# A change to a kernel

A Trainium2 kernel in Tile. Each change is traced through the code before it is run; then its result is given, and at the end why.

## The inputs

From the reference program:

~~~python
D_MODEL = 1024
BATCH = 1
SEQ = 256
DEPTH = 2
GRID_W = 64
CTX_LEN = 256
EPS = 1e-6
ROPE_BASE = 10000.0
ATTN_BLOCK = 128
A_HEADS = 4
A_DK = 128
A_DV = 128
A_WIDTH = A_HEADS * A_DK
HGRN_CHUNK = 16
B_HEADS = 4
B_HALF = 64
B_DV = 2 * B_HALF
B_WIDTH = B_HEADS * B_DV
EVEN_IN = 5 * A_WIDTH + 3 * B_WIDTH
C_HEADS = 16
C_KV_HEADS = 4
C_HEAD_DIM = 64
C_WINDOW = 128
ODD_IN = (C_HEADS + 2 * C_KV_HEADS) * C_HEAD_DIM
N_EXPERTS = 16
N_GROUPS = 4
EXPERTS_PER_GROUP = N_EXPERTS // N_GROUPS
TOP_K = 2
D_EXPERT = 1024
MOE_BLOCK = 128
N_EVEN = (DEPTH + 1) // 2
N_ODD = DEPTH // 2
F32 = jnp.float32
HEAD_DIM = 64
ATT_HEADS = D_MODEL // HEAD_DIM
ATT_WIDTH = ATT_HEADS * HEAD_DIM
ROT_DIM = HEAD_DIM // 4
ROPE_THETA = 500000.0
DILATED_PATTERNS = ((128, 1), (512, 4), (2048, 16))
MAX_REACH = 2048
Q_BLOCK = 128
SSM_WIDTH = D_MODEL // 2
SSM_GROUP = 16
SSM_GROUPS = SSM_WIDTH // SSM_GROUP
SSM_STATE = 64
POOL_WIDTH = 2 * D_MODEL
POOL_WINDOWS = (2, 4, 8, 16)
RMS_EPS = 1e-6
def setup_inputs(seed=0):
    out = dict(first_inputs(seed))
    for name, value in second_inputs(seed + 1).items():
        if name != "x":
            out[name + "_2"] = value
    return out
def setup_inputs(seed=0):
    import zlib
    import numpy as np
    out = dict(_drawn_inputs(seed))
    spreads = {}
    factors = {'hgrn_lb_logits': 8.0,
     'hgrn_onorm_g': 3.212,
     'swa_sink': 8.0,
     'ssm_a_re_2': 200.0,
     'ssm_glu_b_2': 8.0,
     'ssm_a_im_2': 33.768,
     'ssm_log_dt_2': 39.192,
     'ssm_b_re_2': 46.664,
     'ssm_b_im_2': 46.32,
     'ssm_c_re_2': 47.344,
     'ssm_c_im_2': 46.896}
    for name, (base, spread) in spreads.items():
        noise = np.random.default_rng([zlib.crc32(name.encode()), seed]).standard_normal(out[name].shape)
        drawn = base * np.exp(spread * noise) if base else spread * noise
        out[name] = __import__('jax').numpy.asarray(drawn.astype(out[name].dtype))
    for name, factor in factors.items():
        out[name] = (out[name] * factor).astype(out[name].dtype)
    return out
~~~

## The kernel

This version passes the check below. Parts that the changes do not touch are left out, as marked.

~~~python
import itertools
import math
from contextlib import ExitStack
import numpy as np
import concourse.bass as bass
import concourse.tile as tile
from concourse import mybir
from concourse._compat import with_exitstack
from concourse.bass import ds
F32 = mybir.dt.float32
F32R = mybir.dt.float32r
BF16 = mybir.dt.bfloat16
# ... lines 13 to 15 left out
OP = mybir.AluOpType
AX = mybir.AxisListType
P = 128
D = 1024
# ... lines 20 to 37 left out
    same = (i[:, None] // CH) == (i[None, :] // CH)
# ... lines 39 to 77 left out
class Kern:
    NW = 14
    NS = 3
    def __init__(self, ctx, tc, a, out, dbg=None):
# ... lines 82 to 84 left out
        self.R = ctx.enter_context(tc.tile_pool(name="R", bufs=1))
        self.W = ctx.enter_context(tc.tile_pool(name="W", bufs=self.NW))
        self.hl = ctx.enter_context(tc.tile_pool(name="hl", bufs=3))
# ... lines 88 to 92 left out
        on = C.tile([P, P], BF16, name="ones_b")
# ... lines 94 to 107 left out
    def consts(self):
# ... lines 109 to 111 left out
        tmp = self.R.tile([P, D], F32, name="ctmp", tag="big", bufs=5)
        at = 0
# ... lines 114 to 127 left out
    def unit(self, name, dt=F32):
        t = self.W.tile([P, 2048], dt, name=name, tag="w")
        if dt == F32:
            o = LAY["half"][0]
            with self.nc.allow_non_contiguous_dma("small"):
                self.nc.sync.dma_start(t[:, :1], self.a["const"][:, o:o + 1])
        else:
            self.nc.gpsimd.tensor_copy(t[:, :1], self.ident[:, :1])
        return t
# ... lines 137 to 149 left out
    def split(self, v, perm=False):
        nc = self.nc
        k, c = v.shape[1], v.shape[2]
        h = self.hl.tile([P, 1024], F32R, name="wh", tag="wh")[:, :k * c].rearrange("p (k c) -> p k c", k=k)
        l = self.hl.tile([P, 1024], F32R, name="wl", tag="wl")[:, :k * c].rearrange("p (k c) -> p k c", k=k)
# ... lines 155 to 166 left out
    def rows(self, W, K, c0, cn=512, perm=False):
# ... lines 168 to 183 left out
    def feat(self, outs, W, K, c0, x, xs, cn=512, perm=False, chk=False, it=None):
        for k, h, l in it or self.rows(W, K, c0, cn, perm):
            xh, xl = x(k)
            for i, o in enumerate(outs):
                cs = slice(i * P, (i + 1) * P)
                self.mm3(o, h[:, cs], l[:, cs], xh[:, xs], xl[:, xs], k == 0 and not (chk and i % 2), k == K - 1, chk)
    def tokm(self, outs, W, K, c0, x, ts, cn=512, chk=False):
# ... lines 191 to 195 left out
    def rsqrt(self, v, shape):
        nc, wk = self.nc, self.wk
# ... lines 198 to 202 left out
        for _ in range(3):
# ... lines 204 to 211 left out
        nc, wk = self.nc, self.wk
# ... lines 213 to 222 left out
    def rstd_of(self, ss, m, n=D, fac=None):
# ... lines 224 to 226 left out
        if fac is not None:
            for _ in range(2):
                nc.vector.tensor_tensor(v, v, fac, op=OP.mult)
        nc.vector.tensor_scalar(v, v, 1.0 / n, EPS, op0=OP.mult, op1=OP.add)
        return self.rsqrt(v, [P, m])
# ... lines 232 to 241 stand in the diff
        st = ExitStack()
        for i in (self.last_sq, self.last_dg):
            if i is not None:
# ... lines 245 to 260 left out
    def ada_setup(self):
        nc, wk, a = self.nc, self.wk, self.a
# ... lines 263 to 272 left out
        self.md = [self.tc.dram_tile([2, 4, D], F32, name="md%d" % l) for l in range(2)]
# ... lines 274 to 289 left out
        nc, wk, ps = self.nc, self.wk, self.ps
        M = self.C.tile([P, 512], F32, name="M", tag="M", bufs=1)
        ab, gf = self.ada_bias(layer, i, M)
        W = self.a["ada_w"][layer]
# ... lines 294 to 331 left out
    def mod_row(self, layer, r, v, tag, bufs=2, pool=None):
        t = (pool or self.wk).tile([P, D], F32, name="mr", tag=tag, bufs=bufs)
        self.nc.gpsimd.dma_start(t, self.md[layer][r, v:v + 1, :].to_broadcast([P, D]))
# ... lines 335 to 337 left out
    def norm_Ts(self, groups, hT, bank, ahead=None, pool=False, rstd=None):
        nc, wk = self.nc, self.wk
# ... lines 340 to 343 left out
        else:
            rstd = self.rstd_rows([x for g in groups for x in g[0]], D, [hT[1][:, 2 * j:2 * j + 2, sl[i]] for i in range(m) for j in range(4)])
# ... lines 346 to 361 left out
        for q, j in todo:
# ... lines 363 to 365 left out
            _, A, B, _ = groups[j][:4]
# ... lines 367 to 378 left out
    def router_prep(self, layer, NT):
        nc, ps, wk = self.nc, self.ps, self.wk
        nr = (NT + 1) // 2
        self.RG, self.rows2 = [], []
        self.SB = self.C.tile([P, 2, NE], F32, name="SB", tag="SB", bufs=1)
        sp = ps.tile([P, 2, NE], F32, name="sbp", tag="tp", bufs=self.tpb)
        for r in range(nr):
            u = self.W.tile([P, 2, D], F32, name="mrow", tag="w")
            for v in range(2):
                nc.sync.dma_start(u[:, v], self.md[layer][r, v + 1:v + 2, :].to_broadcast([P, D]))
            self.rows2.append(u)
# ... lines 390 to 395 left out
            nc.vector.tensor_reduce(s1, t.rearrange("p k e -> p e k"), axis=AX.X, op=OP.add)
# ... lines 397 to 400 left out
        self.NT = NT
    def router_half(self, c, lp, order):
        nc, ps, wk = self.nc, self.ps, self.wk
        cs = slice(c * 512, (c + 1) * 512)
# ... lines 405 to 407 left out
        for r in order:
            xt = wk.tile([P, 4, 256], F32, name="xrT", tag="g4", bufs=self.g4b)
            for i in range(2):
                X = self.X[2 * r + i]
                tp = ps.tile([P, 4, P], F32, name="tp", tag="tp", bufs=self.tpb)
                for k in range(4):
                    nc.tensor.transpose(tp[:, k, :], X[:, c * 512 + k * P:c * 512 + (k + 1) * P], self.ident)
                nc.scalar.copy(xt[:, :, i * P:(i + 1) * P], tp)
                j = wk.tile([P, 512], F32, name="sq", tag="t2", bufs=self.t2b)
                nc.scalar.activation(j, X[:, cs], AF.Square, accum_out=self.rss[:, 2 * r + i, c:c + 1])
            for j in range(4):
                nc.tensor.matmul(lp[32 * j:32 * j + 32, 256 * r:256 * r + 256], self.RG[r][:, c * 4 + j, :], xt[:, j, :],
# ... lines 420 to 430 stand in the diff
        ls = wk.tile([P, 512], F32, name="ls", tag="t2", bufs=self.t2b)
        nc.vector.tensor_copy(ls[:, :n], lp[:, :n])
        lt = ps.tile([P, 4, P], F32, name="lt", tag="tp", bufs=self.tpb)
        for t in range(NT):
# ... lines 435 to 437 left out
        nc.vector.tensor_scalar(v, v, 1.0 / D, EPS, op0=OP.mult, op1=OP.add)
# ... lines 439 to 442 left out
        nc.vector.tensor_reduce(self.lg, lt[:, :NT, :].rearrange("p t (j e) -> p t e j", j=4)[:, :, :NE, :], axis=AX.X, op=OP.add)
# ... lines 444 to 449 left out
    def layer0(self):
        nc, tc, a = self.nc, self.tc, self.a
        with ExitStack() as st:
# ... lines 453 to 456 left out
            hu = [[self.unit("hT%s%d" % (s, i), F32R) for i in range(2)] for s in "hl"]
            xs = []
            for t in range(4):
                x = self.R.tile([P, D], F32, name="xin", tag="big", bufs=5)
# ... lines 461 to 463 left out
            hk = [[v8(u) for u in p] for p in hu]
# ... lines 465 to 482 left out
            def first():
                nonlocal pre
                for n, _ in enumerate(self.ada_group(0, 0)):
                    if n == 6:
                        pre = itertools.chain([next(pre)], pre)
                HU.extend(v8(self.unit("hu%d" % h)) for h in range(4))
                HU.append(v8(self.unit("vh")))
                S.extend(self.unit("S%d" % d).rearrange("p (n c) -> p n c", n=16) for d in range(2))
# ... lines 491 to 497 left out
            def acc2(tag):
                return [ps.tile([P, 512], F32, name="mm", tag=tag, bufs=4 if tag == "up" else 2) for _ in range(2)]
# ... lines 500 to 512 left out
            Y = [self.R.tile([P, D], F32, name="Y", tag="big", bufs=5) for _ in range(4)]
# ... lines 514 to 518 left out
            def ev_g(t, cs, pm):
                s = wk.tile([P, 256], F32, name="sgg", tag="t2", bufs=self.t2b)
                nc.scalar.activation(s, pm, AF.Sigmoid)
                nc.vector.tensor_tensor(g[t][:, cs], pm, s, op=OP.mult)
# ... lines 523 to 528 left out
            tok_seg(1536, lambda t, cs, pm: nc.vector.tensor_copy(v[:, t, cs], pm))
# ... lines 530 to 543 left out
            tok_seg(3584, lambda t, cs, pm: nc.scalar.copy(va[:, t, cs], pm), "um")
# ... lines 545 to 553 left out
            self.X = []
            W2 = a["even_w_out"][0]
            for t in range(4):
                xt = self.R.tile([P, D], F32, name="xin", tag="big", bufs=5)
                src = a["x"][0] if t < 2 else a["ctx"][0]
                nc.scalar.dma_start(xt, src[(t % 2) * P:(t % 2 + 1) * P, :])
                self.X.append(xt)
            lp = None
            for c in range(2):
                cs = slice(c * 512, (c + 1) * 512)
                o = [ps.tile([P, 512], F32, name="mm", tag="mm" if c and t < 2 else "up", bufs=2 if c and t < 2 else 4) for t in range(4)]
                for k, h, l in self.rows(W2, 8, c * 512):
# ... lines 566 to 569 left out
                    if c == 0 and k == 3:
                        more(100)
                        self.hook = None
                        g1u = self.W.tile([P, 2, D], F32, name="g1", tag="w")
                        for r in range(2):
                            nc.sync.dma_start(g1u[:, r], self.md[0][r, 0:1, :].to_broadcast([P, D]))
# ... lines 576 to 580 left out
                for t in range(4):
                    tt = wk.tile([P, 512], F32, name="tt", tag="t2", bufs=self.t2b)
                    nc.vector.tensor_tensor(tt, o[t], g1[t // 2][:, cs], op=OP.mult)
                    (nc.gpsimd if c and t % 2 else nc.vector).tensor_tensor(self.X[t][:, cs], self.X[t][:, cs], tt, op=OP.add)
# ... lines 585 to 589 left out
        nc, wk = self.nc, self.wk
# ... lines 591 to 600 left out
        nc, wk, a = self.nc, self.wk, self.a
# ... lines 602 to 609 left out
    def hgrn(self, HU, v, Y, S2):
        nc, wk, ps, a = self.nc, self.wk, self.ps, self.a
# ... lines 612 to 633 left out
        for h in range(4):
            o_ps = None
            st = []
            for d in range(2):
# ... lines 638 to 686 left out
                for t in order:
                    cs = range(4) if d == 0 else range(3, -1, -1)
                    for c in cs:
# ... lines 690 to 715 left out
        nc, wk = self.nc, self.wk
        on = self.ong
# ... lines 718 to 720 left out
    def head_norm(self, y, gain, scale):
        nc, wk = self.nc, self.wk
        y3 = y.rearrange("p (h v) -> p h v", v=P)
        sq = wk.tile([P, 4, P], F32, name="hsq", tag="t2", bufs=self.t2b)
        nc.scalar.activation(sq, y3, AF.Square)
        ss = wk.tile([P, 4], F32, name="hss", tag="hss", bufs=2)
        nc.vector.tensor_reduce(ss, sq, axis=AX.X, op=OP.add)
# ... lines 728 to 731 left out
    def diff_attn(self, qT, kT, va, Y, more):
        nc, wk, ps, a = self.nc, self.wk, self.ps, self.a
# ... lines 734 to 739 left out
        nc.vector.tensor_reduce(e, pr, axis=AX.X, op=OP.add)
# ... lines 741 to 747 left out
        for t in range(4):
# ... lines 749 to 752 left out
            for h in range(4):
# ... lines 754 to 758 left out
                for m in range(2):
                    nc.vector.tensor_reduce(nm[:, m:m + 1], sp[m][:, :kn], axis=AX.X, op=OP.max)
# ... lines 761 to 779 left out
    def route(self, NT, CB):
# ... lines 781 to 791 left out
        nc.vector.tensor_reduce(gs,pr,axis=AX.X,op=OP.max)
        gm=w.tile([P,NT],F32,name="gm",tag="gm",bufs=1)
        nc.vector.tensor_reduce(gm,gs,axis=AX.X,op=OP.max)
# ... lines 795 to 797 left out
        nc.vector.tensor_reduce(gm,gs,axis=AX.X,op=OP.max)
# ... lines 799 to 807 left out
        for r in range(2):
            nc.vector.tensor_reduce(gm,sm,axis=AX.X,op=OP.max)
# ... lines 810 to 812 left out
            nc.vector.tensor_reduce(gm,o,axis=AX.X,op=OP.max)
# ... lines 814 to 833 left out
        nc.vector.tensor_reduce(mx,pp[:1,NT,:],axis=AX.X,op=OP.max)
# ... lines 835 to 845 left out
        def weights():
            nc.vector.tensor_reduce(wts,tmp,axis=AX.X,op=OP.add)
# ... lines 848 to 859 left out
        def rows_of(es):
# ... lines 861 to 870 left out
            nc.vector.tensor_reduce(tokf[:,es],ip[:,es,0:2],axis=AX.X,op=OP.add)
            nc.vector.tensor_reduce(wrow[:,es],ip[:,es,2:5],axis=AX.X,op=OP.add)
# ... lines 873 to 880 left out
        nc.vector.tensor_reduce(pl,tm2,axis=AX.X,op=OP.add)
        nc.vector.tensor_tensor(tm2,oh,consts['eid'][:,None,None,:].to_broadcast([P,2,NT,NE]),op=OP.mult)
        ex=w.tile([P,2,NT],F32,name="ex",tag="ex",bufs=1)
        nc.vector.tensor_reduce(ex,tm2,axis=AX.X,op=OP.add)
        inn=w.tile([P,2,NT],F32,name="inn",tag="inn",bufs=1)
        nc.vector.tensor_scalar(inn,pl,float(CB),None,op0=OP.is_lt)
        R=dict(idx=idx,wts=wts,cnt=cnt,mxi=mxi,ex=ex,pl=pl,inn=inn,tokf=tokf,wrow=wrow,oh=oh_)
        if CB==128:
# ... lines 889 to 896 left out
            R.update(dest=dest)
        return R
    def ffn(self, layer, NT, CB, rs, after, side=None):
        nc, tc, a = self.nc, self.tc, self.a
        wg, wu, wd = a["moe_w_gate"][layer], a["moe_w_up"][layer], a["moe_w_down"][layer]
        with ExitStack() as st:
            self.ps = ps = st.enter_context(tc.tile_pool(name="psM%d" % layer, bufs=1, space=bass.MemoryType.PSUM, reuse_waits="tile"))
            self.wk = wk = st.enter_context(tc.tile_pool(name="wkM%d" % layer, bufs=1, reuse_waits="tile"))
# ... lines 905 to 911 stand in the diff
                yd = tc.dram_tile([(NE - self.NS) * CB + 1, D], F32, name="yd%d" % layer)
                z = wk.tile([1, D], F32, name="zrow", tag="yg", bufs=self.ygb)
                nc.vector.memset(z, 0.0)
                nc.gpsimd.dma_start(yd[(NE - self.NS) * CB:, :], z)
# ... lines 916 to 931 stand in the diff
                    nc.scalar.copy(b[1], h)
                    self.last_p = e.tensor_tensor(b[2], h, b[1], op=OP.subtract).ins
                    self.hb.append(b)
            tc.keep_in_program_order(nc.scalar.preload_act_table_set("silu_and_others"))
            R = self.route(NT, CB)
            g2u = self.W.tile([P, 2, D], F32, name="g2", tag="w")
            g2 = {}
            for i, r in enumerate(sorted(set(rs))):
                nc.sync.dma_start(g2u[:, i], self.md[layer][r, 3:4, :].to_broadcast([P, D]))
# ... lines 941 to 948 left out
                nc.vector.tensor_tensor(xs[t], xs[t], f, op=OP.add)
            def add_ps(t, c, o, n):
                if big:
                    if n % 2 == 0:
# ... lines 953 to 959 stand in the diff
                self.squares(t, c, big)
            if not big:
                nc.gpsimd.tensor_tensor(self.fpg, self.fpg, self.preg[:, 0], op=OP.mult)
            self.nss = self.C.tile([P, 4, 2], F32, name="nss", tag="rss", bufs=1)
            over = lambda: self.overflow(NT, CB, wg, wu, wd, h2d, R, self.K, add1)
            if big:
                self.run_moe(NT, wg, wu, wd, h2d, yd, R, add, add_ps, over, after)
            else:
                self.run_small(NT, wg, wu, wd, R, add_ps, over, after, side)
    def preload(self, layer, n):
        self.pre = [self.wload(self.a["moe_w_gate"][layer][0], 2 * i, 2, 0, D) for i in range(n)]
    def gather(self, CB, h2d, idx, e, slot=0):
        nc, w, ps, ident = self.nc, self.wk, self.ps, self.ident
        if CB == 128:
            u = self.xu[slot % 2]
            xh, xl = u[:, 0], u[:, 1]
            xg = w.tile([P, D], F32, name="xg", tag="xg", bufs=1)
            nc.gpsimd.indirect_dma_start(out=xg[:], out_offset=None, in_=h2d[:, :], in_offset=bass.IndirectOffsetOnAxis(ap=idx[:, e:e + 1], axis=0))
            for q in range(2):
                tp = ps.tile([P, 4, P], F32, name="tp", tag="tp", bufs=self.tpb)
                for c in range(4):
                    nc.tensor.transpose(tp[:, c, :], xg[:, (q * 4 + c) * P:(q * 4 + c + 1) * P], ident)
# ... lines 982 to 988 stand in the diff
            nc.tensor.transpose(tp[:, c, :], xg[:, c * P:(c + 1) * P], ident)
        nc.vector.tensor_copy(xT.rearrange("p (h c) s -> p c h s", h=2), tp.rearrange("p c (h s) -> p c h s", h=2))
        return xT
    def mm(self, CB, out, x, load, mid=None):
        nc = self.nc
        for k0 in range(0, 8, 2):
# ... lines 995 to 997 left out
            for k in range(k0, k0 + 2):
                if CB == 128:
                    h, l = self.split(v[:, k - k0:k - k0 + 1])
                    for f in range(2):
                        cs = slice(f * 512, (f + 1) * 512)
                        self.mm3(out[:, f], x[0][:, k], x[1][:, k], h[:, 0, cs], l[:, 0, cs], k == 0, k == 7)
# ... lines 1004 to 1007 left out
    def gate(self, CB, xT, lg, mid=None):
        nc, w, ps = self.nc, self.wk, self.ps
        shp = [P, 2, 512] if CB == 128 else [P, 512]
        G = ps.tile(shp, F32, name="G", tag="G", bufs=1)
        self.mm(CB, G, xT, lg, mid)
        s = w.tile(shp, F32, name="s", tag="s", bufs=1 if CB == 128 else 2)
# ... lines 1014 to 1019 left out
    def up(self, CB, s, xT, lu):
        nc, ps = self.nc, self.ps
        U = ps.tile([P, 2, 512] if CB == 128 else [P, 512], F32, name="U", tag="U", bufs=1)
        self.mm(CB, U, xT, lu)
# ... lines 1024 to 1028 left out
    def gu(self, CB, xT, lg, lu):
        s = self.gate(CB, xT, lg)
        self.up(CB, s, xT, lu)
        return s
    def hidden_T(self, CB, s):
        nc, w, ps, ident = self.nc, self.wk, self.ps, self.ident
        if CB == 128:
            hT = (self.hu[:, 0], self.hu[:, 1])
# ... lines 1037 to 1041 left out
        else:
            hT = w.tile([P, 8, CB], F32, name="hTe", tag="hTe", bufs=2)
# ... lines 1044 to 1048 left out
    def down(self, CB, s, ld, store, wr=None, hT=None):
        nc, w, ps = self.nc, self.wk, self.ps
        hT = hT or self.hidden_T(CB, s)
        shp = [P, 2, 512] if CB == 128 else [P, 512]
        Y = ps.tile(shp, F32, name="Y", tag="Y", bufs=1)
# ... lines 1054 to 1060 stand in the diff
        elif CB == 128:
            nc.vector.tensor_copy(y[:, 0], Y[:, 0])
            nc.scalar.copy(y[:, 1], Y[:, 1])
        else:
            nc.vector.tensor_copy(y, Y)
        store(y)
    def run_moe(self, NT, wg, wu, wd, h2d, yd, R, add, add_ps, over, after):
        nc, tc, w, ps, CB = self.nc, self.tc, self.wk, self.ps, P
        ld = lambda W: (lambda k: self.pre.pop(0) if self.pre else self.wload(W, k, 2, 0, D))
        order = list(range(2, NT)) + [0, 1]
        n0 = NE - self.NS
        ohT, ys = [], []
        def onehot(i):
            for t in range(NT):
                f = w.tile([P, 1], F32, name="tokt", tag="tokt", bufs=2)
                nc.vector.tensor_scalar(f, R["tokf"][:, n0 + i:n0 + i + 1], -float(P * t), None, op0=OP.add)
                nc.vector.tensor_scalar(ohT[0][:, i * NT + t], self.K["iota"], f, None, op0=OP.is_equal)
        def parts(i, c, Y):
            wr = R["wrow"][:, n0 + i:n0 + i + 1]
# ... lines 1080 to 1095 left out
        xT = self.gather(CB, h2d, R["idx"], 0, 0)
        s = self.gate(CB, xT, ld(wg[0]))
        for e in range(NE - 1):
            xn = self.gather(CB, h2d, R["idx"], e + 1, e + 1)
            self.up(CB, s, xT, ld(wu[e]))
            if e == NE // 2:
                self.late = [self.last_l, self.last_h, self.last_m, self.last_dma]
            xT = xn
            hT = []
            old = s
            s = self.gate(CB, xT, ld(wg[e + 1]), lambda: hT.extend(self.hidden_T(CB, old)))
            if e < n0:
                self.down(CB, None, ld(wd[e]), lambda y: nc.gpsimd.dma_start(yd[e * CB:e * CB + CB, :], y.rearrange("p h c -> p (h c)")),
                          R["wrow"][:, e:e + 1], hT)
            else:
                if e == n0:
                    got = [self.fetch(order[0], R, yd)]
                    for i, t in enumerate(order):
                        if i + 1 < NT:
                            got.append(self.fetch(order[i + 1], R, yd))
                        add(t, got[i])
                    ohT.append(self.W.tile([P, 16, P], F32R, name="ohT", tag="w"))
# ... lines 1118 to 1123 left out
        self.up(CB, s, xT, ld(wu[e]))
# ... lines 1125 to 1131 left out
        for c in range(2):
            cs = slice(c * 512, (c + 1) * 512)
            for i, v in enumerate(vs):
                h, l = self.split(v[:, :, cs])
# ... lines 1136 to 1143 left out
    def run_small(self, NT, wg, wu, wd, R, add_ps, over, after, side=None):
        nc, w, ps, CB = self.nc, self.wk, self.ps, 64
        ld = lambda W: (lambda k: self.pre.pop(0) if self.pre else self.wload(W, k, 2, 0, D))
        acc = [[ps.tile([P, 512], F32, name="acc", tag="acc", bufs=2 * NT) for _ in range(2)] for _ in range(NT)]
        tokt = w.tile([P, NT, NE], F32, name="tokt", tag="tokt", bufs=1)
        for t in range(NT):
            nc.vector.tensor_scalar(tokt[:, t], R["tokf"], -float(P * t), None, op0=OP.add)
        def rows(e):
            tp = ps.tile([P, 8, CB], F32, name="xp", tag="tp", bufs=self.tpb)
            for k in range(8):
                for i in range(3):
                    for t in range(NT):
                        nc.tensor.matmul(tp[:, k, :], self.hb[t][i][:, k * P:(k + 1) * P], R["oh"][:, t, e, :CB],
                                         start=(i == 0 and t == 0), stop=(i == 2 and t == NT - 1))
            xT = w.tile([P, 8, CB], F32, name="xT", tag="xT", bufs=2)
            self.last_v = nc.vector.tensor_copy(xT, tp).ins
            return xT
        def sums(e, Y):
# ... lines 1162 to 1169 stand in the diff
            def f():
                for y in (yh, yl):
                    for t in range(NT):
                        for c in range(2):
                            r = slice(64 * c, 64 * c + 64)
                            nc.tensor.matmul(acc[t][c], ohT[r, t], y[r], start=(e == 0 and y is yh), stop=(e == NE - 1 and y is yl))
            return f
        xT = rows(0)
        s = self.gate(CB, xT, ld(wg[0]))
        pend = None
        for e in range(NE):
# ... lines 1181 to 1186 left out
            self.up(CB, s, xT, ld(wu[e]))
# ... lines 1188 to 1191 left out
            for _ in range(2):
# ... lines 1193 to 1201 left out
            xT = xn
# ... lines 1203 to 1212 left out
    def overflow(self, NT, CB, wg, wu, wd, h2d, R, consts, add):
        nc,w,tc=self.nc,self.wk,self.tc
        CO=NT*P-CB; nb=CO//CB
        with ExitStack() as late:
            for i in self.late:
                late.enter_context(tc.issue_after(i))
# ... lines 1219 to 1230 stand in the diff
            zi=w.tile([P,NE*CO//P],I32,name="zi",tag="zi",bufs=1)
            nc.vector.memset(zi,0)
            nc.sync.dma_start(tabo.rearrange("(p c) one -> p (c one)",p=P),zi)
            tok=w.tile([P,4],I32,name="tok",tag="tok",bufs=1)
            nc.gpsimd.iota(tok,pattern=[[P,4]],base=0,channel_multiplier=1)
            o=w.tile([P,2,NT],F32,name="dof",tag="dof",bufs=1)
            nc.vector.scalar_tensor_tensor(o,R['ex'],float(CO),R['pl'],op0=OP.mult,op1=OP.add)
            nc.vector.scalar_tensor_tensor(o,R['inn'],float(BIG),o,op0=OP.mult,op1=OP.add)
            do=w.tile([P,2,NT],I32,name="do",tag="do",bufs=1)
            nc.vector.tensor_scalar(do,o,-float(CB),None,op0=OP.add)
            for r in range(2):
# ... lines 1242 to 1248 stand in the diff
                    with tc.If(creg>(b+1)*CB):
                        self.block(CB,CO,e,b,wg,wu,wd,h2d,ydo,tabo,consts)
# ... lines 1251 to 1257 stand in the diff
                        f=y
                        nc.vector.tensor_scalar(f,y,R['wts'][:,r,t:t+1],None,op0=OP.mult)
                    else:
                        nc.vector.scalar_tensor_tensor(f,y,R['wts'][:,r,t:t+1],f,op0=OP.mult,op1=OP.add)
# ... lines 1262 to 1264 left out
    def block(self, CB, CO, e, b, wg, wu, wd, h2d, yd, tab, consts):
# ... lines 1266 to 1274 left out
        def ld(W):
            V = W.rearrange("e (k p) c -> e p k c", p=P)
            def f(k):
                v = self.ou[k // 2].rearrange("p (k c) -> p k c", k=2)
# ... lines 1279 to 1281 left out
        xT = self.gather(CB, h2d, ix, 0)
        s = self.gu(CB, xT, ld(wg), ld(wu))
# ... lines 1284 to 1290 left out
    def fetch(self, t, R, yd):
        u = [self.wk.tile([P, D], F32, name="yg", tag="yg", bufs=self.ygb) for _ in range(2)]
        for r in range(2):
            self.nc.gpsimd.indirect_dma_start(out=u[r], out_offset=None, in_=yd[:, :],
                                              in_offset=bass.IndirectOffsetOnAxis(ap=R["dest"][:, r, t:t + 1], axis=0))
        return u
    def units1(self):
        v4 = lambda t: t.rearrange("p (k c) -> p k c", k=8)
        hT = [[v4(self.unit("h1%d%d" % (r, i), F32R)) for i in range(2)] for r in range(2)]
        kv = self.unit("kv1")
        self.l1 = (hT, kv[:, :1024].rearrange("p (k c) -> p k c", k=2), kv[:, 1024:].rearrange("p (t c) -> p t c", t=4),
                   v4(self.unit("q1")))
    def layer1(self):
        nc, tc, a = self.nc, self.tc, self.a
        with ExitStack() as st:
# ... lines 1306 to 1311 left out
            for r in (1, 0):
                self.norm_T(self.X[2 * r:2 * r + 2], self.AT[1, r], self.BT[1, r], hT[r], 0, rstd[:, 2 * r:2 * r + 2])
# ... lines 1314 to 1324 left out
            up = [ps.tile([P, 512], F32, name="mm", tag="up", bufs=4) for _ in range(4)]
            behind = self.behind_norm()
            for k, h, l in self.rows(W, 8, 1024):
                f, e = k == 0, k == 7
                for r in (1, 0):
                    xh, xl = hT[r][0][:, k], hT[r][1][:, k]
                    for i in range(2):
                        cs = slice(i * P, (i + 1) * P)
                        self.mm3(up[i][:, 256 * r:256 * r + 256], h[:, cs], l[:, cs], xh, xl, f and r == 1, e, True)
# ... lines 1334 to 1343 left out
            def queries(s):
                b = [ps.tile([P, 2, 256], F32, name="qb", tag="mm", bufs=2) for _ in range(2)]
# ... lines 1346 to 1353 left out
            def attend(s, t):
                pT = [self.W.tile([P, 4, 4, P], F32, name="pT", tag="w") for _ in range(2)]
                for i in range(4):
# ... lines 1357 to 1367 left out
                    for m in range(2):
                        nc.vector.tensor_reduce(nm[:, m:m + 1], sp[m], axis=AX.X, op=OP.max)
# ... lines 1370 to 1402 left out
            for c in range(2):
                cs = slice(c * 512, (c + 1) * 512)
                o = [ps.tile([P, 512], F32, name="mm", tag="up", bufs=4) for _ in range(2)]
                for q in range(2):
                    w = self.W.tile([P, 4, 512], F32, name="wch", tag="w")
                    for m in range(2):
                        nc.sync.dma_start(w[64 * m:64 * m + 64], W[q, m, :, :, cs])
# ... lines 1410 to 1421 left out
                for t in range(2):
                    tt = wk.tile([P, 512], F32, name="tt", tag="t2", bufs=self.t2b)
                    nc.vector.tensor_tensor(tt, o[t], g1[:, cs], op=OP.mult)
                    (nc.gpsimd if c and t else nc.vector).tensor_tensor(self.X[t][:, cs], self.X[t][:, cs], tt, op=OP.add)
# ... lines 1426 to 1430 left out
        nc, wk = self.nc, self.wk
# ... lines 1432 to 1456 left out
    def sincos_small(self, b, n):
        nc, wk = self.nc, self.wk
        tt = self.hl.tile([P, 1024], F32, name="sct", tag="wh")
# ... lines 1460 to 1486 left out
    def ssm_prep(self):
        nc, wk, ps, a = self.nc, self.wk, self.ps, self.a
        V = nc.vector
        self.Eu = [self.unit("rotE%d" % q) for q in range(4)]
        self.E = [u.rearrange("p (c j t) -> p c j t", c=2, j=4) for u in self.Eu]
        self.rho = self.C.tile([P, 16], F32, name="rho")
        big = lambda nm: self.R.tile([P, D], F32, name=nm, tag="big", bufs=5)
        v4 = lambda t: t.rearrange("p (c q i) -> p c q i", q=4, i=P)
        self.LB = v4(big("LB"))
        self.LC = (v4(big("LCa")), v4(big("LCb")))
        hl = lambda nm, tag: self.hl.tile([P, 1024], F32, name=nm, tag=tag)
        t0 = hl("pr0", "wh")
        raw = t0[:16, :384].rearrange("p (c i) -> p c i", c=3)
        nc.gpsimd.dma_start(raw[:, 0].rearrange("i (g p) -> i g p", g=2), a["ssm_a_re_2"][0].rearrange("(i g) p -> i g p", g=2))
        nc.gpsimd.dma_start(raw[:, 1].rearrange("i (g p) -> i g p", g=2), a["ssm_a_im_2"][0].rearrange("(i g) p -> i g p", g=2))
        ld = wk.tile([16, 2], F32, name="ldt", bufs=1)
        with nc.allow_non_contiguous_dma("small"):
            nc.gpsimd.dma_start(ld, a["ssm_log_dt_2"].rearrange("o (i g) -> (o i) g", g=2))
# ... lines 1505 to 1508 left out
        are, aim, ldt = (wk.tile([P, 16], F32, name="sp%d" % c, bufs=1) for c in range(3))
        for c, t in enumerate((are, aim, ldt)):
            V.tensor_copy(t, tp[:, c, :16])
        dt = self.exp_small(ldt, 16, t0[:, 640:])
        yield
        ar = wk.tile([P, 16], F32, name="ar", bufs=1)
        V.tensor_tensor(ar, are, dt, op=OP.mult)
        bb = t0[:, 384:512].rearrange("p (k i) -> p k i", k=8)
# ... lines 1517 to 1519 left out
        rho, em1 = self.exp_small(ar, 16, t0[:, 768:], minus1=True)
# ... lines 1521 to 1528 left out
        V.tensor_tensor(den, are, are, op=OP.mult)
# ... lines 1530 to 1533 left out
        V.tensor_tensor(cr, nr, are, op=OP.mult)
# ... lines 1535 to 1537 left out
        V.tensor_tensor(ci, ni, are, op=OP.mult)
# ... lines 1539 to 1542 left out
        tb = hl("pr1", "wl")
        tx = hl("pr2", "wl")
        B = [tb[:, 256 * c:256 * c + 256].rearrange("p (i h) -> p i h", i=16) for c in range(2)]
# ... lines 1546 to 1566 left out
        for c, nm in enumerate(("ssm_c_re_2", "ssm_c_im_2")):
            tc_ = hl("pr3", "wl")
# ... lines 1569 to 1581 left out
        E = self.E
# ... lines 1583 to 1585 left out
        c1 = t0[:, 512:640]
        V.tensor_scalar(c1, co, 1.0, None, op0=OP.add)
        for k in range(8):
            n = 2 ** k
            for q in range(4):
# ... lines 1591 to 1595 left out
                et = hl("pr4", "wl").rearrange("p (c j t) -> p c j t", c=2, j=4)
# ... lines 1597 to 1605 left out
    def post(self, o, g, out=None):
        nc, wk = self.nc, self.wk
        ss = wk.tile([P, 2, 2], F32, name="ss", tag="ss", bufs=2)
        for t in range(2):
            for c in range(2):
                j = wk.tile([P, 512], F32, name="sq", tag="t2", bufs=self.t2b)
# ... lines 1612 to 1614 left out
        nc.vector.tensor_scalar(v, v, 1.0 / D, EPS, op0=OP.mult, op1=OP.add)
        r = self.rsqrt(v, [P, 2])
        for t in range(2):
            for c in range(2):
                cs = slice(c * 512, (c + 1) * 512)
                y = wk.tile([P, 512], F32, name="yn", tag="t2", bufs=self.t2b)
                nc.vector.scalar_tensor_tensor(y, o[2 * t + c], r[:, t:t + 1], g[:, cs], op0=OP.mult, op1=OP.mult)
                (nc.gpsimd if c else nc.vector).tensor_tensor(self.X[t][:, cs], self.X[t][:, cs], y, op=OP.add)
                if out is not None:
                    (nc.scalar if c else nc.sync).dma_start(out[t * P:(t + 1) * P, cs], self.X[t][:, cs])
    def out_proj(self, o, W, k0, n, K, m, first, last):
        for i0 in range(k0, k0 + n, 2):
            w = self.wload(W, i0, 2, 0, D)
            for k in range(i0, i0 + 2):
                h, l = self.split(w[:, k - i0:k - i0 + 1])
                mh, ml = m(k)
                for t in range(2):
                    ts = slice(t * P, (t + 1) * P)
                    for c in range(2):
                        cs = slice(c * 512, (c + 1) * 512)
                        self.mm3(o[2 * t + c], mh[:, ts], ml[:, ts], h[:, 0, cs], l[:, 0, cs], first and k == k0, last and k == k0 + n - 1)
    def proj2(self, x, W, K, c0, tag, bufs):
        b = [self.ps.tile([P, 2, 256], F32, name="pj", tag=tag, bufs=bufs) for _ in range(2)]
        self.feat([b[i // 2][:, i % 2] for i in range(4)], W, K, c0, x, slice(0, 256), chk=True)
        return b
    def gains2(self):
        self.gains = self.W.tile([P, 2, D], F32, name="gains", tag="w")
        self.nc.sync.dma_start(self.gains[:, 0], self.a["final_norm_g"].rearrange("(o c) -> o c", o=1).to_broadcast([P, D]))
        self.nc.sync.dma_start(self.gains[:, 1], self.a["post_norm_2"][0:1, :].to_broadcast([P, D]))
    def units2(self):
        v8 = lambda t: t.rearrange("p (k c) -> p k c", k=8)
        self.e2 = [v8(self.unit("h2%d" % i, F32R)) for i in range(2)], v8(self.unit("ug")), v8(self.unit("ms", F32R))
    def even2(self):
        nc, tc, a = self.nc, self.tc, self.a
        with ExitStack() as st:
# ... lines 1650 to 1658 left out
            xs = self.X[:2]
# ... lines 1660 to 1677 left out
            ma = [v8(self.unit("ma%d" % i, F32R)) for i in range(2)]
            for s in range(2):
# ... lines 1680 to 1685 left out
                o = [ps.tile([P, 512], F32, name="pv", tag="pj", bufs=4) for _ in range(2)]
# ... lines 1687 to 1694 left out
            o = [ps.tile([P, 512], F32, name="yo", tag="pj", bufs=4) for _ in range(4)]
# ... lines 1696 to 1698 left out
    def dil_pair(self, j, qT, kT, v, ga, dil, ma):
        nc, wk, ps = self.nc, self.wk, self.ps
# ... lines 1701 to 1709 left out
        for m in range(2):
            for t in range(2):
                o, n = cols[t]
                nc.vector.tensor_tensor(pe[:, m, o:o + n], sp[m][:, o:o + n], dil[:, t * 256:t * 256 + n], op=OP.add)
                nc.vector.tensor_reduce(nm[:, 2 * m + t:2 * m + t + 1], pe[:, m, o:o + n], axis=AX.X, op=OP.max)
# ... lines 1715 to 1746 left out
    def ssm(self, uT, gs, mh):
        nc, wk, ps, a = self.nc, self.wk, self.ps, self.a
# ... lines 1749 to 1756 left out
        for q in range(4):
            yp = ps.tile([P, 256], F32, name="yps", tag="yp", bufs=1)
            zs = []
            for j in range(4):
# ... lines 1761 to 1765 left out
                E = self.E[q]
                cs, sn = (E[:, c, j, None, :].to_broadcast([P, 2, 256]) for c in range(2))
                m1 = wk.tile([P, 2, 256], F32, name="m1", tag="t2", bufs=self.t2b)
                m2 = wk.tile([P, 2, 256], F32, name="m2", tag="t2", bufs=self.t2b)
                V.tensor_tensor(m1, bu, cs, op=OP.mult)
# ... lines 1771 to 1778 left out
                nc.gpsimd.tensor_tensor(zc, z, cs, op=OP.mult)
# ... lines 1780 to 1797 left out
    def odd2(self):
        nc, tc, a = self.nc, self.tc, self.a
        with ExitStack() as st:
# ... lines 1801 to 1805 left out
            hT = [v8(self.unit("h3%d" % i, F32R)) for i in range(2)]
            self.norm_T(self.X[:2], self.preg[:, 1], None, hT, 0)
# ... lines 1808 to 1812 left out
            pg = self.R.tile([P, D], F32, name="postg", tag="big", bufs=5)
            nc.gpsimd.dma_start(pg, a["post_norm_2"][1:2, :].to_broadcast([P, D]))
            W, W2 = a["odd_w_in_2"][0], a["odd_w_out_2"][0]
            o = None
            def inputs(g):
                ug = v8(self.unit("ug%d" % g))
# ... lines 1819 to 1886 left out
~~~

## The check

Each version is built for the chip and then run in the instruction-level simulator with its race detector on. The run must end, and the outputs must be finite and agree with the reference within bounds. A version can fail by a data race, a semaphore race, a deadlock, NaN or inf, wrong values, a read of memory that it has not written, or a refusal by the build. The simulator fills memory that was never written with NaN and refuses most reads of bytes that still belong to an earlier tile. Tile gives a tile its slot at its first write; tiles of one tag take their slots in the order in which the code first writes them, while other ready work may be reordered; a deadlock over slots is found when the kernel is built.

## Change 1, to the kernel above

~~~diff
--- before.py
+++ after.py
@@ -232,10 +232,13 @@
     def squares(self, t, c, big):
         nc, wk = self.nc, self.wk
         cs = slice(c * 512, (c + 1) * 512)
-        j = wk.tile([P, 512], F32, name="sq", tag="yg", bufs=self.ygb)
+        tags = [("yg", self.ygb)] if big else [("xT", 2), ("hTe", 2)]
+        tag, bufs = tags[0]
+        j = wk.tile([P, 512], F32, name="sq", tag=tag, bufs=bufs)
         self.last_sq = nc.scalar.activation(j, self.X[t][:, cs], AF.Square, accum_out=self.nss[:, t, c:c + 1]).ins
         if not big:
-            j = wk.tile([P, 512], F32, name="sqg", tag="yg", bufs=self.ygb)
+            tag, bufs = tags[1]
+            j = wk.tile([P, 512], F32, name="sqg", tag=tag, bufs=bufs)
             nc.vector.tensor_tensor(j, self.X[t][:, cs], self.gains[:, 0, cs], op=OP.mult)
             self.last_sq = nc.scalar.activation(j, j, AF.Square, accum_out=self.nss[:, 2 + t, c:c + 1]).ins
     def behind_norm(self):
@@ -420,11 +423,15 @@
                                  start=first, stop=c == 1, skip_group_check=True)
             first = False
     def x_gain(self, NT):
-        self.XG = [self.W.tile([P, 2, D], F32, name="xg", tag="w") for _ in range((NT + 1) // 2)]
+        if NT == 4:
+            u = [self.W.tile([P, 2, D], F32, name="xg", tag="w") for _ in range((NT + 1) // 2)]
+            self.XG = [u[t // 2][:, t % 2] for t in range(NT)]
+        else:
+            self.XG = [self.R.tile([P, D], F32, name="xg", tag="big", bufs=5) for _ in range(NT)]
         for c in range(2):
             cs = slice(c * 512, (c + 1) * 512)
             for t in range(NT):
-                self.nc.gpsimd.tensor_tensor(self.XG[t // 2][:, t % 2, cs], self.X[t][:, cs], self.rows2[t // 2][:, 1, cs], op=OP.mult)
+                self.nc.gpsimd.tensor_tensor(self.XG[t][:, cs], self.X[t][:, cs], self.rows2[t // 2][:, 1, cs], op=OP.mult)
     def router_end(self, lp):
         nc, ps, wk, NT = self.nc, self.ps, self.wk, self.NT
         n = NT * P
@@ -905,7 +912,7 @@
             big = CB == 128
             self.tpb = 2 if big else 1
             self.t2b = 2
-            self.ygb = 4 if big else 2
+            self.ygb = 4
             h2d = tc.dram_tile([NT * P, D], F32, name="h2d%d" % layer)
             xs = self.X[:NT]
             if big:
@@ -916,16 +923,18 @@
                 self.xu = [self.unit("xu%d" % i, F32R).rearrange("p (b k c) -> p b k c", b=2, k=8) for i in range(2)]
                 self.hu = wk.tile([P, 2, 8, P], F32R, name="hu", bufs=1)
             self.hb = []
+            if not big:
+                hu = wk.tile([P, 6, D], BF16, name="hb", bufs=1)
+                hb = [hu[:, i] for i in range(6)]
             for t in range(NT):
-                h = self.XG[t // 2][:, t % 2]
+                h = self.XG[t]
                 with tc.issue_after(self.last_af):
                     nc.scalar.mul(h, h, self.rstd[:, t:t + 1])
                 nc.gpsimd.tensor_tensor(h, h, self.rows2[t // 2][:, 0], op=OP.add)
                 if big:
                     nc.scalar.dma_start(h2d[t * P:(t + 1) * P, :], h)
                 else:
-                    u = self.W.tile([P, 4, D], BF16, name="hb", tag="w")
-                    b = [u[:, i] for i in range(3)]
+                    b = hb[3 * t:3 * t + 3]
                     e = nc.gpsimd if t else nc.vector
                     nc.scalar.copy(b[0], h)
                     e.tensor_tensor(h, h, b[0], op=OP.subtract)
@@ -953,7 +962,7 @@
                         self.fs = wk.tile([P, 2, 512], F32, name="fs", tag="s", bufs=1)
                     f = self.fs[:, n % 2]
                 else:
-                    f = wk.tile([P, 512], F32, name="fs", tag="yg", bufs=self.ygb)
+                    f = wk.tile([P, 512], F32, name="fs", tag="s", bufs=2)
                 cs = slice(c * 512, (c + 1) * 512)
                 nc.vector.tensor_tensor(f, o, g2[rs[t]][:, cs], op=OP.mult)
                 (nc.gpsimd if n % 2 else nc.vector).tensor_tensor(xs[t][:, cs], xs[t][:, cs], f, op=OP.add)
@@ -982,7 +991,7 @@
                 self.split_evac(xh[:, q * 4:q * 4 + 4, :], xl[:, q * 4:q * 4 + 4, :], tp)
             return (xh, xl)
         xT = w.tile([P, 8, CB], F32, name="xT", tag="xT", bufs=2)
-        xg = w.tile([P, 512], F32, name="xg", tag="yg", bufs=self.ygb)
+        xg = w.tile([P, 512], F32, name="xg", tag="s", bufs=2)
         nc.gpsimd.indirect_dma_start(out=xg[:], out_offset=None, in_=h2d.rearrange("t (h c) -> (t h) c", h=2), in_offset=bass.IndirectOffsetOnAxis(ap=idx[:, e:e + 1], axis=0))
         tp = ps.tile([P, 4, P], F32, name="tp", tag="tp", bufs=self.tpb)
         for c in range(4):
@@ -1054,7 +1063,7 @@
         self.mm(CB, Y, hT, ld)
         if store is None:
             return Y
-        y = w.tile(shp, F32, name="y", tag="yg", bufs=self.ygb)
+        y = w.tile(shp, F32, name="y", tag="yg", bufs=self.ygb) if CB == 128 else w.tile(shp, F32, name="y", tag="xT", bufs=2)
         if wr is not None:
             nc.vector.tensor_scalar(y[:, 0], Y[:, 0], wr, None, op0=OP.mult)
             nc.scalar.mul(y[:, 1], Y[:, 1], wr)
@@ -1162,8 +1171,8 @@
             ohT = w.tile([P, NT, P], F32R, name="ohT", tag="ohT", bufs=2)
             for t in range(NT):
                 nc.vector.tensor_scalar(ohT[:, t], self.K["iota"], tokt[:, t, e:e + 1], None, op0=OP.is_equal)
-            yh = w.tile([P, 512], F32R, name="yh", tag="yh", bufs=2)
-            yl = w.tile([P, 512], F32R, name="yl", tag="yl", bufs=2)
+            yh = w.tile([P, 512], F32R, name="yh", tag="yh", bufs=1)
+            yl = w.tile([P, 512], F32R, name="yl", tag="yl", bufs=1)
             wr = R["wrow"][:, e:e + 1]
             nc.scalar.mul(yh, Y, wr)
             nc.vector.scalar_tensor_tensor(yl, Y, wr, yh.bitcast(F32), op0=OP.mult, op1=OP.subtract)
@@ -1219,12 +1228,13 @@
             mreg=nc.values_load(R['mxi'][:1,0:1],min_val=0,max_val=NT*P)
         with tc.If(mreg>CB):
             tabo=tc.dram_tile([NE*CO,1],I32,name="tabo%d"%CB); ydo=tc.dram_tile([NE*CO,D],F32,name="ydo%d"%CB)
-            z=w.tile([P,D],F32,name="zo",tag="yg",bufs=self.ygb)
+            self.ou=[self.unit("ou%d"%i) for i in range(4)]
+            z=self.ou[0][:,:D]
             nc.vector.memset(z,0.0)
             for i in range(NE*CO//P): nc.sync.dma_start(ydo[i*P:(i+1)*P,:],z)
             if CB==64:
                 for t in range(NT):
-                    h=w.tile([P,D],F32,name="ho",tag="yg",bufs=self.ygb)
+                    h=self.ou[1+t][:,:D]
                     nc.vector.tensor_tensor(h,self.hb[t][0],self.hb[t][1],op=OP.add)
                     nc.vector.tensor_tensor(h,h,self.hb[t][2],op=OP.add)
                     nc.sync.dma_start(h2d[t*P:(t+1)*P,:],h)
@@ -1242,7 +1252,6 @@
                 for t in range(NT):
                     nc.gpsimd.indirect_dma_start(out=tabo[:,:],out_offset=bass.IndirectOffsetOnAxis(ap=do[:,r,t:t+1],axis=0),
                         in_=tok[:,t:t+1],in_offset=None,bounds_check=NE*CO-1,oob_is_err=False)
-            self.ou=[self.unit("ou%d"%i) for i in range(4)]
             with tc.For_i(0,NE) as e:
                 creg=nc.values_load(R['cnt'][:1,ds(e,1)],min_val=0,max_val=NT*P)
                 with tc.For_i(0,nb) as b:
@@ -1251,7 +1260,7 @@
             for t in range(NT):
                 f=None
                 for r in range(2):
-                    y=w.tile([P,D],F32,name="yg",tag="yg",bufs=self.ygb)
+                    y=self.ou[2*(t%2)+r][:,:D]
                     nc.vector.memset(y,0.0)
                     nc.gpsimd.indirect_dma_start(out=y[:],out_offset=None,in_=ydo[:,:],in_offset=bass.IndirectOffsetOnAxis(ap=do[:,r,t:t+1],axis=0),bounds_check=NE*CO-1,oob_is_err=False)
                     if r==0:
~~~

### Trace

1. Hunks in order.
- `squares`: when not `big`, `j` moves from tag `yg` to `xT` (first) and `hTe` (second), bufs 2.
- `x_gain`: `XG` becomes a list of [P, D] items. With NT == 4 they are views of two W units; otherwise they are NT tiles of R tag `big`, bufs 5.
- `ffn`: `ygb` is 4 always.
- `ffn`: small case takes one wk tile `hb`, [P, 6, D] BF16, instead of one W unit per t; `h = self.XG[t]`.
- `add_ps`: small `fs` moves from `yg` to `s`, bufs 2.
- `gather`: 64-row `xg` moves to `s`, bufs 2.
- `down`: `y` for CB 64 moves to `xT`, bufs 2.
- `sums`: `yh`, `yl` go from 2 bufs to 1.
- `overflow`: `ou` units are created at the start; `z`, `h` and the final `y` become views of them.

2. `squares` shapes. `[P, 512]` F32 is 2048 bytes per partition. `xT` and `hTe` are `[P, 8, CB]` F32 with CB = 64, also 2048 bytes, so neither tag grows. Can a live `xT` or `hTe` block the slot? `squares` is called from `add_ps`, which evacuates the accumulators `acc`. Those are complete only after the matmul with `stop=(e == NE - 1 and y is yl)`. By then the last `xT` has been read by `up` and the last `hTe` by `down`. Each j's last access is its own activation. In the big case `tags[0]` is `("yg", 4)`, as before, and `tags[1]` is not indexed.

3. `x_gain` for layer 0, NT = 4: `u[t // 2][:, t % 2]` for t = 0..3 gives u0/0, u0/1, u1/0, u1/1, the same bytes as the old `self.XG[t // 2][:, t % 2]`. Each column half c is written by the gpsimd multiply before `nc.scalar.mul(h, h, ...)` reads it.

4. `x_gain` for NT = 2: does `big` with 5 slots have room? X[0..3] take four slots from the end of layer 0. X[2] and X[3] have their last printed read in layer 1's `norm_T(self.X[2 * r:2 * r + 2], ...)` at r = 1, and layer 1's `ffn` uses `self.X[:NT]`. So XG[0] may take the fifth slot and XG[1] the slot of X[2] or X[3], whose readers precede the output projection that feeds X[0] and X[1]. If `mod_row` puts one gate row in the same tag (its caller is not printed), the count is X0, X1, gate, XG0, XG1 = 5, which still fits.

5. The next users of `big`: `LB`, `LCa`, `LCb` in `ssm_prep`. With X0 and X1 that makes 5, so both XG tiles must be free by then. XG's last readers are the copy into `b[1]` and the subtract into `b[2]` in `ffn`, before `route`. `ssm_prep` is a generator, and `run_small` takes a `side`. If that side is `ssm_prep`, the three tiles are first written after XG's readers in code order, and only a wait results. The call is left out; a generator advanced before `x_gain` would over-subscribe the tag at 7 tiles of 5. The printed signature `side=None` points to the former. This remains the weakest spot.

6. `hb`. `hb[3 * t:3 * t + 3]` gives indices 0..2 for t = 0 and 3..5 for t = 1, and six exist. `rows` reads `self.hb[t][i][:, k * P:(k + 1) * P]` for i = 0..2; each is [P, D] BF16 and is written by the scalar copies and the subtract. Vector and gpsimd write disjoint slices of one tile, and dependencies follow accesses, so `rows` waits for the slices it reads. Matmul with BF16 from SBUF is unchanged. The tile lives in wk until `overflow`, which runs inside `ffn` and therefore inside the pool.

7. Space in the layer 1 pool. `hb` adds 6 × 1024 × 2 = 12288 bytes. The old `yg` maximum there was `zo`/`ho`/`yg` at [P, D] F32 = 4096 × 2 bufs = 8192. All printed small users of `yg` (`squares`, `fs`, `xg`, `y`, and the three in `overflow`) are moved away, so 8192 bytes go. `yh` and `yl` lose one 2048-byte buffer each, 4096 in all. Net: 12288 − 8192 − 4096 = 0. `s`, `xT` and `hTe` keep size and bufs. R keeps 5 × 4096 and W keeps 14 slots. In layer 0 `ygb` was already 4 with 4096-byte tiles, so nothing grows. No total can be formed, but the difference is zero.

8. Tag `s`. `gate` takes `s` with bufs 2 at CB 64, [P, 512]. In `block`, `gather` first writes `xg` (slot 0), the four transposes read it, then `gate` writes `s` (slot 1). In the main loop at most two gate tiles overlap, and no `xg` occurs there since `rows` builds xT. `fs` comes after the last `down`. Nothing holds a slot for ever.

9. `down`'s `y` in `xT`: `store is None` returns early for `run_small`; only `block` reaches `y`. There the gathered xT holds one slot and y takes the other, and xT's last read is in `up`. The copy is whole, [P, 512] to [P, 512].

10. `yh`/`yl` with one buffer. `sums(e)` writes both, and the matmuls are in the returned `f`, held as `pend`. Could `sums(e+1)` need the slot while `f` of e is not yet issued? The lines that call `pend` are left out. If the call stands before the next `sums`, expert 1's `yh` waits for expert 0's matmuls: yh(0) written, 8 matmuls, yh(1) written. If the call stands after the next `sums`, the tensor matmuls of expert 0 depend only on yh(0), yl(0), ohT(0) and `acc`, none of which waits on yh(1); other ready work may go ahead, so a cycle is not implied by the dataflow. Within `sums`, `yl` reads `yh` of the same trip. The last trip, e = 15, has no successor.

11. `overflow`, early part. `unit` writes column 0 by DMA from `const`; then memset covers columns 0..1023 of `ou[0]`, and the DMAs read just those. With CB 64, NT = 2 the `h` views are `ou[1]` and `ou[2]`, fully written by the first add. The W demand of four units existed inside the same `If`; three W units (one XG, two hb) are no longer held in layer 1.

12. Do weights in `block` clobber these views? `ld` fills `self.ou[k // 2]`, k = 0, 2, 4, 6, hence ou[0..3]. The stores of `z` and `h` are earlier accesses of the same tiles, so the load DMA gets a wait on their completion. That tracked wait is the ordering that the Trainium skill's DMA page gives a kernel author, the completion semaphore.

13. Final part. t = 0 uses ou[0], ou[1]; t = 1 uses ou[2], ou[3]; t = 2 (layer 0) reuses ou[0], ou[1] after `add` of t = 0 has read `f`; t = 3 reuses ou[2], ou[3]. For r = 1, `f` is the even view and `y` the odd one, hence distinct bytes. Memset precedes each gather, so skipped out-of-bounds rows read zero.

14. Weighing: each printed access has a tracked order, the shapes agree and the layer 1 space cancels exactly. The riskiest new access is the write of XG into `big`; it closes by the last read of X[2:4] in `norm_T` and by XG's last read before `route`. The unseen `pend` and `side` call sites leave a small chance of a slot deadlock. The forecast is a pass.

Verdict before the run: it passes the check (chance of passing: 83 in 100).

### Result

The version passed the check.

## Why change 1 passed

A near version deadlocked:

~~~text
DeadlockException: Deadlock detected!
Tile pr3_12451 (needed by I-12452, InstDMACopy from kernel.py::1576) is waiting for a slot of tag 'wl' of pool 'hl' (bufs=3); all of that tag's slots are held by pr0_12009, pr1_12270, pr2_12271.
Tile sct_12072 (needed by I-12073, InstTensorScalarPtr from kernel.py::1469) is waiting for a slot of tag 'wh' of pool 'hl' (bufs=3); all of that tag's slots are held by hb_11488, hb_11489, hb_11490.
Tile ohT_12773 (needed by I-12774, InstTensorScalarPtr from kernel.py::1170) is waiting for a slot of tag 'ohT' (without tag= or offset=, a tile's tag is its name) of pool 'wkM1' (bufs=2); all of that tag's slots are held by ohT_12359, ohT_12566.
[cut]
~~~

From that version to this one (the hunks that bear on the fault; 10 others are left out):

~~~diff
--- before.py
+++ after.py
@@ -922,6 +925,6 @@
             self.hb = []
             if not big:
-                hb = [self.hl.tile([P, 2, D], BF16, name="hb", tag="wh") for _ in range(3)]
-                hb = [u[:, i] for u in hb for i in range(2)]
+                hu = wk.tile([P, 6, D], BF16, name="hb", bufs=1)
+                hb = [hu[:, i] for i in range(6)]
             for t in range(NT):
                 h = self.XG[t]
@@ -1502,5 +1505,5 @@
         self.LC = (v4(big("LCa")), v4(big("LCb")))
         hl = lambda nm, tag: self.hl.tile([P, 1024], F32, name=nm, tag=tag)
-        t0 = hl("pr0", "wl")
+        t0 = hl("pr0", "wh")
         raw = t0[:16, :384].rearrange("p (c i) -> p c i", c=3)
         nc.gpsimd.dma_start(raw[:, 0].rearrange("i (g p) -> i g p", g=2), a["ssm_a_re_2"][0].rearrange("(i g) p -> i g p", g=2))
~~~

The place that could most easily break is the long-lived `hb`. Expert after expert reads it through `self.hb[t][i]` in `rows`, and `overflow` reads it again, so its storage is free only at the end of `ffn`. Here `hu = wk.tile([P, 6, D], BF16, name="hb", bufs=1)` gives it a tag of its own.

The near version took `self.hl.tile([P, 2, D], BF16, name="hb", tag="wh")` three times from a pool with `bufs=3`. Its message shows all `wh` slots held by `hb_11488`, `hb_11489`, `hb_11490` while `sct_12072` waits. `sincos_small` takes `sct` from `wh`, so work written among the experts needs a slot that only later readers free. That is the rule, from the code and the message: a tag filled by tiles that live across a phase cannot serve a tile first written within it if the last readers of those tiles wait behind that write.

`pr0` was also in `wl` there; with `pr1` and `pr2` it filled the three slots when `pr3_12451` waited. Likely that wait and `ohT_12773` are consequences; the message is cut and no run separates them. Here `t0 = hl("pr0", "wh")` leaves `wl` one slot beside `pr1` and `pr2`, and `wh` is free of `hb`. The near deadlock came at build, so no program reached a chip.

The trace in hindsight. Step 6 carried the most, with `hb` in wk until `overflow`, but it never asked what the shared `hl` tags would have cost, so the risk that the near version met was only half closed. Recounted: step 7 gives 12288 − 8192 − 4096 = 0, and step 10's matmuls are 2 × 2 × 2 = 8.

Steps 5 and 10 rested on left-out calls of `side` and `pend`, step 4 on an unseen `mod_row` caller, step 9 on part of `block`, and step 13 on the hidden `add`. The pass settles the slot doubts of steps 4, 5 and 10. The near message also puts `pr0_12009` after `hb_11490`, which agrees with step 5's reading.

To carry over. When a tile read throughout a phase moves into a pool shared with other code, count that tag's slots against every tile first written before its last reader, side generators included.
